# A change to a kernel

A Trainium2 kernel in Tile. Each change is traced through the code before it is run; then its result is given, and at the end why.

## The inputs

From the reference program:

~~~python
D_MODEL = 2048
BATCH = 1
SEQ = 256
DEPTH = 1
HEAD_DIM = 128
ATTN_HEADS = 8
ATTN_KV_HEADS = 2
ATTN_GROUP = ATTN_HEADS // ATTN_KV_HEADS
WINDOW = 128
ATTN_BLOCK = 128
N_BUCKETS = 32
MAX_DISTANCE = 128
DN_HEADS = 8
DN_KEY_DIM = 128
DN_VAL_DIM = 128
CONV_WIDTH = 5
DN_CHUNK = 64
MIX_WIDTH = ATTN_HEADS * HEAD_DIM + DN_HEADS * DN_VAL_DIM
PEER_HEADS = 8
PEER_NKEYS = 128
PEER_EXPERTS = PEER_NKEYS * PEER_NKEYS
PEER_QDIM = 256
PEER_HALF = PEER_QDIM // 2
PEER_TOPK = 16
PEER_BLOCK = 128
DEEPNORM_ALPHA = (2.0 * DEPTH) ** 0.25
DEEPNORM_BETA = (8.0 * DEPTH) ** -0.25
LN_EPS = 1e-5
RMS_EPS = 1e-6
SPLIT_SIZES = (ATTN_HEADS * HEAD_DIM, ATTN_KV_HEADS * HEAD_DIM, ATTN_KV_HEADS * HEAD_DIM,
               DN_HEADS * DN_KEY_DIM, DN_HEADS * DN_KEY_DIM, DN_HEADS * DN_VAL_DIM, DN_HEADS * DN_VAL_DIM,
               2 * DN_HEADS, 2 * DN_HEADS)
IN_WIDTH = int(sum(SPLIT_SIZES))
SPLIT_POINTS = tuple(int(c) for c in np.cumsum(SPLIT_SIZES)[:-1])
def setup_inputs(seed: int = 0) -> dict:
    key = jax.random.key(seed)
    ks = jax.random.split(key, 17)
    f32 = jnp.float32
    nrm = lambda k, shape, scale: jax.random.normal(k, shape, f32) * scale
    x = nrm(ks[0], (BATCH, SEQ, D_MODEL), 1.0)
    w_in = nrm(ks[1], (DEPTH, D_MODEL, IN_WIDTH), D_MODEL ** -0.5)
    conv_w = nrm(ks[2], (DEPTH, CONV_WIDTH, CONV_CH), CONV_WIDTH ** -0.5)
    a_log = jnp.log(jax.random.uniform(ks[3], (DEPTH, 2, DN_HEADS), f32, 1.0, 16.0))
    dt = jnp.exp(jax.random.uniform(ks[4], (DEPTH, 2, DN_HEADS), f32, math.log(1e-3), math.log(1e-1)))
    dt_bias = dt + jnp.log(-jnp.expm1(-dt))
    dn_norm_w = 1.0 + nrm(ks[5], (DEPTH, DN_VAL_DIM), 0.02)
    attn_sink = nrm(ks[6], (DEPTH, ATTN_HEADS), 0.5)
    rel_bias = nrm(ks[7], (N_BUCKETS, ATTN_HEADS), 0.5)
    w_out = nrm(ks[8], (DEPTH, MIX_WIDTH, D_MODEL), MIX_WIDTH ** -0.5 * DEEPNORM_BETA)
    ln1_g = 1.0 + nrm(ks[9], (DEPTH, D_MODEL), 0.02)
    ln1_b = nrm(ks[10], (DEPTH, D_MODEL), 0.02)
    peer_wq = nrm(ks[11], (DEPTH, D_MODEL, PEER_HEADS * PEER_QDIM), D_MODEL ** -0.5)
    peer_keys = nrm(ks[12], (DEPTH, 2, PEER_NKEYS, PEER_HALF), PEER_HALF ** -0.5)
    peer_u = nrm(ks[13], (DEPTH, PEER_EXPERTS, D_MODEL), D_MODEL ** -0.5)
    peer_v = nrm(ks[14], (DEPTH, PEER_EXPERTS, D_MODEL), DEEPNORM_BETA * PEER_HEADS ** -0.5)
    ln2_g = 1.0 + nrm(ks[15], (DEPTH, D_MODEL), 0.02)
    ln2_b = nrm(ks[16], (DEPTH, D_MODEL), 0.02)
    return {"x": x, "w_in": w_in, "conv_w": conv_w, "a_log": a_log, "dt_bias": dt_bias,
            "dn_norm_w": dn_norm_w, "attn_sink": attn_sink, "rel_bias": rel_bias, "w_out": w_out,
            "ln1_g": ln1_g, "ln1_b": ln1_b, "peer_wq": peer_wq, "peer_keys": peer_keys,
            "peer_u": peer_u, "peer_v": peer_v, "ln2_g": ln2_g, "ln2_b": ln2_b}
def setup_inputs(seed=0):
    import zlib
    import numpy as np
    out = dict(_drawn_inputs(seed))
    spreads = {}
    factors = {'dn_norm_w': 7.108, 'attn_sink': 41.436, 'ln2_g': 7.541, 'ln2_b': 7.966, 'rel_bias': 4.424}
    for name, (base, spread) in spreads.items():
        noise = np.random.default_rng([zlib.crc32(name.encode()), seed]).standard_normal(out[name].shape)
        drawn = base * np.exp(spread * noise) if base else spread * noise
        out[name] = __import__('jax').numpy.asarray(drawn.astype(out[name].dtype))
    for name, factor in factors.items():
        out[name] = (out[name] * factor).astype(out[name].dtype)
    return out
~~~

## The kernel

This version passes the check below. Parts that the changes do not touch are left out, as marked.

~~~python
from contextlib import ExitStack
import numpy as np
import concourse.bass as bass
from concourse import mybir
F32 = mybir.dt.float32
F32R = mybir.dt.float32r
BF16 = mybir.dt.bfloat16
F16 = mybir.dt.float16
U32 = mybir.dt.uint32
AF = mybir.ActivationFunctionType
ALU = mybir.AluOpType
AX = mybir.AxisListType
PSUM = bass.MemoryType.PSUM
DRAM = bass.MemoryType.DRAM
P = 128
T = 256
TB = 2
D = 2048
KT = 16
AH = 8
KVH = 2
DH = 8
ALPHA = 2.0 ** 0.25
LN_EPS = 1e-5
RMS_EPS = 1e-6
QK_SCALE = 128.0 ** -0.5
NEG = -1e30
GATE = 2.0 ** 14
NJ = 128
JH = 64
AHEAD = 200
ORDER = [0, 1, 4, 5, 2, 6, 7, 3]
LAST = {3: 0, 6: 4, 7: 7}
GROUP = 8
XP = [(0, 1), (1, 3), (4, 4), (8, 4), (12, 4)]
WAV = [(0, 1), (1, 3), (4, 3), (7, 3), (10, 3), (13, 3)]
WARM = 12
WARM1 = 10
UP = 2
DECAYS = {(1, 1): (2, 3), (2, 1): (3, 4), (3, 1): (4, 5), (3, 4): (5, 6), (4, 1): (6, 8)}
EXPS = {(2, 4): (2, 4), (4, 4): (4, 8)}
DEEP = 8
LATE = 4
HOLD = 4
HELD = 4
JS = [*range(JH, NJ), *range(JH)]
HF = NJ - HELD
CUTS = [[(0, 512, 0), (1024, 1536, 1), (512, 1024, 0), (1536, 2048, 1)],
        [(1664, 2048, 1), (0, 640, 0), (640, 1280, 0), (1280, 1664, 0)]]
def build(tc, a, dbg=None):
    nc = tc.nc
    show = dbg or (lambda *_: None)
    ctx = ExitStack()
    with ctx:
        base = ctx.enter_context(tc.tile_pool(name="base", bufs=1))
        stm = ctx.enter_context(tc.tile_pool(name="stm", bufs=2))
        sml = ctx.enter_context(tc.tile_pool(name="sml", bufs=2))
        psum = ctx.enter_context(tc.tile_pool(name="psum", bufs=4, space=PSUM))
        dram = ctx.enter_context(tc.tile_pool(name="dram", bufs=1, space=DRAM))
        def gps():
            t = psum.tile([P, 512], F32, tag="g", name="gps", bufs=2)
            return t
        turn = [False, 0]
        def fps():
            turn[1] += turn[0]
            return (gps, sps)[turn[1] % 2]()
        def cps():
            t = psum.tile([P, 512], F32, tag="c", name="cps", bufs=4)
            return t
        def sps():
            t = psum.tile([P, 512], F32, tag="s", name="sps", bufs=2)
            return t
        def row(src):
            return bass.AP(tensor=src.tensor, offset=src.offset, ap=[[0, P], [1, D]])
        share = [128]
        depth = [stm, 4]
        def stream(src, w=512, into=None):
            n = src.shape[1]
            raw = stm.tile([P, 1024], F32, tag="raw", name="raw", bufs=3)
            nc.sync.dma_start(raw[:, :n], src)
            parts = []
            for c in range(0, n, w):
                if into:
                    hi, lo = (t[:, c // w] for t in into)
                else:
                    hi = depth[0].tile([P, 512], F32R, tag="hi", name="hi", bufs=depth[1])
                    lo = depth[0].tile([P, 512], F32R, tag="lo", name="lo", bufs=depth[1])
                m = w - share[0]
                with tc.high_priority(offset=AHEAD):
                    nc.scalar.activation(hi[:, :w], raw[:, c:c + w], AF.Copy)
                    nc.vector.tensor_sub(lo[:, :m], raw[:, c:c + m], hi[:, :m].bitcast(F32))
                    if m < w:
                        nc.gpsimd.tensor_sub(lo[:, m:w], raw[:, c + m:c + w], hi[:, m:w].bitcast(F32))
                parts.append((hi, lo))
            return parts
        def stationary(src):
            for half in range(2):
                parts = stream(src[half])
                for k in range(8):
                    hi, lo = parts[k // 4]
                    c = slice(k % 4 * P, k % 4 * P + P)
                    yield half * 8 + k, hi[:, c], lo[:, c]
        def block(src, m2):
            ps = fps()
            for kt, hi, lo in stationary(src):
                big = lambda s, e: nc.tensor.matmul(ps, hi, m2[:, kt].rearrange("p a t -> p (a t)"), start=s, stop=e)
                small = lambda: nc.tensor.matmul(ps[:, :T], lo, m2[:, kt, 0], start=False, stop=False)
                if kt < KT - 1:
                    big(kt == 0, False)
                    small()
                else:
                    small()
                    big(False, True)
            return ps
        def pieces(src, m2):
            ps = fps()
            for kt, hi, lo in stationary(src):
                for i, (w, s) in enumerate(((hi, 0), (hi, 1), (lo, 0))):
                    nc.tensor.matmul(ps[:, :T], w, m2[:, kt, s], start=kt == 0 and i == 0,
                                     stop=kt == KT - 1 and i == 2)
                if kt in (5, 10):
                    yield
            return ps[:, :T]
        def narrow(src, m2):
            gen = pieces(src, m2)
            while True:
                try:
                    next(gen)
                except StopIteration as e:
                    return e.value
        def w_out_mms(acc, parts, p, first, last, tbs=(0, 1)):
            for c, (hi, lo) in enumerate(parts):
                for tb in tbs:
                    r = slice(tb * P, tb * P + P)
                    for j, (n, w) in enumerate(((0, hi), (0, lo), (1, hi))):
                        nc.tensor.matmul(acc[tb], mix2[:, p * 2 + c, n, r], w, start=first and c + j == 0,
                                         stop=last and c == 1 and j == 2)
        def w_out_quarter(q, acc):
            for p in ORDER:
                w_out_mms(acc, stream(a["w_out"][q, p]), p, p == ORDER[0], p == ORDER[-1])
                yield
        def gather(ps, out):
            tmp = uw.tile([P, T], F32, tag="tmp", name="tmp")
            nc.scalar.activation(tmp, ps[:, T:], AF.Copy)
            nc.vector.tensor_add(out, ps[:, :T], tmp)
        ident = base.tile([P, P], F32)
        nc.gpsimd.dma_start(ident, a["c_ident"])
        mhalf = base.tile([P, 4], F32)
        nc.vector.memset(mhalf, -0.5)
        def scales(st):
            mv = sml.tile([P, 2], F32, tag="mv", name="mv")
            nc.vector.bn_aggr(mv, st)
            ve = sml.tile([P, 1], F32, tag="ve", name="ve")
            nc.vector.tensor_scalar_add(ve, mv[:, 1:2], LN_EPS)
            rs = sml.tile([P, 1], F32, tag="rs", name="rs")
            nc.gpsimd.tensor_tensor(rs, ve, mhalf[:, :1], op=ALU.pow)
            nb = sml.tile([P, 1], F32, tag="nb", name="nb")
            nc.vector.scalar_tensor_tensor(nb, mv[:, 0:1], -1.0, rs, op0=ALU.mult, op1=ALU.mult)
            return rs, nb, mv[:, 0:1]
        mpool = ctx.enter_context(tc.tile_pool(name="mpool", bufs=1))
        x2 = mpool.tile([P, KT, 2, T], F32R, tag="m2", name="x2")
        hnat_d = dram.tile([T, D], F32)
        fd = dram.tile([AH, 511], F32)
        fw_d = dram.tile([AH, P, 512], F32)
        lsc = dram.tile([DH, 4, 4, 32, 32], F32)
        xsc = dram.tile([DH, 4, 4, 32, 32], F32)
        V = nc.vector
        G = nc.gpsimd
        with tc.tile_pool(name="mixp", bufs=1) as mixp:
            mix2 = mixp.tile([P, KT, 2, T], F32R)
            with tc.tile_pool(name="fc", bufs=1) as fc, tc.tile_pool(name="fw", bufs=2) as fw:
                def big(name):
                    t = fw.tile([P, 8, P], F32, tag="big", name=name, bufs=4)
                    return t
                def load_x(k, n):
                    raw = big("xr").rearrange("p (k u) t -> p k (u t)", u=2)[:, :n]
                    nc.sync.dma_start(raw, a["xT"][:, k * T:(k + n) * T].rearrange("p (k t) -> p k t", t=T))
                    return k, n, raw
                def split_x(k, n, raw):
                    nc.scalar.activation(x2[:, k:k + n, 0], raw, AF.Copy)
                    nc.vector.tensor_sub(x2[:, k:k + n, 1], raw, x2[:, k:k + n, 0].bitcast(F32))
                rest = fw.tile([P, 512], BF16, tag="c2", name="rest", bufs=5)
# ... lines 183 to 186 left out
                avs = fc.tile([P, TB, KVH, P], F32)
                ba = fc.tile([P, TB, 32], F32)
# ... lines 189 to 191 left out
                for m, (k0, n) in enumerate(WAV):
# ... lines 193 to 197 left out
                    for k, (hi, lo) in enumerate(parts):
                        kt = k0 + k
                        c = slice(0, 288)
                        for tb in range(TB):
                            r = slice(tb * P, tb * P + P)
                            nc.tensor.matmul(pav[tb][:, :288], x2[:, kt, 0, r], hi[:, c], start=kt == 0, stop=False)
                            nc.tensor.matmul(pav[tb][:, :288], x2[:, kt, 0, r], lo[:, c], start=False, stop=False)
# ... lines 205 to 210 left out
                cst = fc.tile([P, 801], F32)
                nc.sync.dma_start(cst, a["consts"])
                sel = fc.tile([96, 32], BF16)
                nc.gpsimd.dma_start(sel, a["c_sel"])
                cut = np.cumsum([0, 16, 16, 2 * P, 120, 3 * P, 1, AH])
                part = [cst[:, i:j] for i, j in zip(cut[:-1], cut[1:])]
                dtb, nea, nw, sink = part[0], part[1], part[5], part[6]
                negm, lvl = (part[i].rearrange("p (n i) -> p n i", i=P) for i in (2, 4))
                tri = fw.tile([P, 2, P], F32, tag="c2", name="tri", bufs=5)
                nc.gpsimd.dma_start(tri, a["c_tri"])
                cw = part[3].rearrange("p (n i) -> p n i", i=5)
                ones = fw.tile([P, P], F32, tag="c2", name="ones", bufs=5)
                V.memset(ones, 1.0)
                relb = fc.tile([33, AH], F32)
                nc.gpsimd.dma_start(relb[:32], a["rel_bias"])
                V.memset(relb[32:33], NEG)
                def gt(name):
                    t = fc.tile([P, TB, 16], F32, name=name)
                    return t
                def gw(name):
                    t = fw.tile([P, TB, 16], F32, tag="t1", name=name, bufs=8)
                    return t
                b16 = lambda t: t[:, None, :].to_broadcast([P, TB, 16])
                beta = gt("beta")
                nc.scalar.activation(beta, ba[:, :, 0:16], AF.Exp, scale=-1.0)
# ... lines 236 to 258 left out
                at = fc.tile([P, DH, 4, P], F32)
                lm = fc.tile([P, DH, 4, P], F32)
                kqs = fc.tile([P, DH, TB, 2, P], F32)
                rvs = fc.tile([P, DH, TB, P], F32)
                brks = fc.tile([P, DH, TB, 2], F32)
                ris = fc.tile([P, DH, 2, TB], F32)
                rqs = fc.tile([P, DH, TB], F32)
                pads = []
                for i in range(2):
                    t = fc.tile([P, T + 4], F32, name=f"pad{i}")
# ... lines 269 to 271 left out
                def decay(h):
                    pd = cps()
                    for m in range(4):
                        r = h * 4 + m
                        nc.tensor.matmul(pd[:, m * P:m * P + P], sel[:, r:r + 1].to_broadcast([96, P]), grow,
                                         start=True, stop=True)
                    for tb in range(TB):
                        for d in range(2):
                            m = tb * 2 + d
                            col = gc[:, tb, d * 8 + h:d * 8 + h + 1]
                            V.scalar_tensor_tensor(at[:, h, m], pd[:, m * P:m * P + P], col, negm[:, d],
                                                   op0=ALU.subtract, op1=ALU.add)
                            if d:
                                V.scalar_tensor_tensor(lm[:, h, m], pd[:, m * P:m * P + P], col, negm[:, 0],
                                                       op0=ALU.subtract, op1=ALU.subtract)
                def decay_exp(h0, h1):
                    nc.scalar.activation(at[:, h0:h1], at[:, h0:h1], AF.Exp)
                    for h in range(h0, h1):
                        nc.scalar.activation(lm[:, h, 1::2], lm[:, h, 1::2], AF.Exp, scale=-1.0)
                split = lambda x: x.rearrange("p (b t) -> p b t", b=TB)
                m4 = lambda t: t.rearrange("p (b d) i -> p b d i", b=TB)
                def conv(i, h, out):
                    pad = pads[(h * 3 + i) % 2]
                    nc.scalar.activation(pad[:, 2:T + 2], narrow(a["wT"][10 + i * 8 + h], x2), AF.Copy)
                    ch = i * 8 + h
                    cv = fw.tile([P, T], F32, tag="t1", name="cv", bufs=8)
                    nc.scalar.activation(cv, pad[:, 0:T], AF.Copy, scale=cw[:, ch, 0:1])
                    for o in range(1, 5):
                        V.scalar_tensor_tensor(cv, pad[:, o:o + T], cw[:, ch, o:o + 1], cv,
                                               op0=ALU.mult, op1=ALU.add)
                    nc.scalar.activation(out, split(cv), AF.Silu)
                def prepare(h):
                    kq = kqs[:, h]
                    vt = fw.tile([P, TB, P], F32, tag="t1", name="vt", bufs=8)
# ... lines 306 to 311 left out
                    ss = fw.tile([P, 2, TB], F32, tag="ss", name="ss")
# ... lines 313 to 328 left out
                    rk = fw.tile([P, TB], F32, tag="rk", name="rk")
# ... lines 330 to 332 left out
                    brk = brks[:, h]
                    G.tensor_tensor(brk, beta[:, :, h::8], ri[:, 0, :, None].to_broadcast([P, TB, 2]), op=ALU.mult)
                    nbrk = fw.tile([P, TB, 2], F32, tag="nbrk", name="nbrk")
                    V.tensor_scalar_mul(nbrk, brk, -1.0)
# ... lines 337 to 343 left out
                    for tb in range(TB):
                        for d in range(2):
                            m = tb * 2 + d
                            V.scalar_tensor_tensor(lm[:, h, m], gr[:, tb, 0], nbrk[:, tb, d:d + 1],
                                                   lm[:, h, m] if d else at[:, h, m], op0=ALU.mult, op1=ALU.mult)
                    V.tensor_mul(m4(at[:, h]), gr[:, :, 1:2].to_broadcast([P, TB, 2, P]), m4(at[:, h]))
                    if h in LAST:
                        h0 = LAST[h]
                        for b in range(4):
                            r = slice(b * 32, b * 32 + 32)
                            nc.sync.dma_start(lsc[h0:h + 1, :, b].rearrange("h m r c -> r (h m) c"),
                                              lm[r, h0:h + 1, :, r].rearrange("r h m c -> r (h m) c"))
                def substitute(h0):
                    hs = slice(h0, h0 + GROUP)
                    n = GROUP * 16
                    rows = lambda t: t[:n].rearrange("p m i -> p (m i)")
                    lp = rows(big("lp")).rearrange("p (r c) -> p r c", c=32)
                    nc.sync.dma_start(lp, lsc[hs].rearrange("h m b r c -> (h m b) r c"))
# ... lines 362 to 367 left out
                    for i in range(1, 32):
                        tv = tm[:, :i * i].rearrange("p (c m) -> p c m", m=i)
                        V.tensor_mul(tv, xp[:, :i, :i].rearrange("p m c -> p c m"),
                                     lp[:, None, :i, i].to_broadcast([n, i, i]))
                        V.tensor_reduce(xp[:, i, :i], tv, axis=AX.X, op=ALU.add)
                        yield
                    nc.sync.dma_start(xsc[hs].rearrange("h m b r c -> (h m b) (r c)"), xf_)
                    for b in range(4):
                        r = slice(b * 32, b * 32 + 32)
                        nc.sync.dma_start(lm[r, hs, :, r].rearrange("r h m c -> r (h m) c"),
                                          xsc[hs, :, b].rearrange("h m r c -> r (h m) c"))
                    yield
                def chain(h):
                    kq, rv, brk = kqs[:, h], rvs[:, h], brks[:, h]
                    lt = lm[:, h]
                    flat = lambda t: t.rearrange("p m i -> p (m i)")
                    quad = lambda t: t.rearrange("p (m i) -> p m i", m=4)
                    def flip(x):
                        pt = cps()
                        for m in range(4):
                            nc.tensor.transpose(pt[:, m * P:m * P + P], x[:, m], ident)
                        nc.scalar.activation(flat(x[:, 4:]), pt, AF.Copy)
                    def off(x, li):
                        pp = cps()
                        for m in range(4):
                            nc.tensor.matmul(pp[:, m * P:m * P + P], lt[:, m], x[:, m], start=True, stop=True)
                        pm = fw.tile([P, 4, P], F32, tag="c2", name="pm", bufs=5)
                        V.tensor_mul(pm, quad(pp), lvl[:, li:li + 1].to_broadcast([P, 4, P]))
                        return pm
                    x0 = big("x0")
                    G.tensor_tensor(x0[:, :4], lt, lvl[:, 2:3].to_broadcast([P, 4, P]), op=ALU.mult)
                    yield
                    pm = off(x0, 0)
                    flip(x0)
                    kd = fw.tile([P, 2, P], F32, tag="t1", name="kd", bufs=8)
                    rb = fw.tile([P, TB, P], F32, tag="t1", name="rb", bufs=8)
                    nb = fw.tile([P, 1], F32, tag="nb", name="nb")
# ... lines 405 to 431 left out
                    vn = fw.tile([P, 4, P], F32, tag="c2", name="vn", bufs=5)
# ... lines 433 to 441 left out
                    st = fw.tile([P, 2, P], F32, tag="t1", name="st", bufs=8)
# ... lines 443 to 449 left out
                    ob = fw.tile([P, TB, P], F32, tag="t1", name="ob", bufs=8)
# ... lines 451 to 453 left out
                    for tb in range(TB):
                        d = 1 - tb
                        nc.scalar.activation(ob[:, tb], pkq[:, tb, 1], AF.Copy,
                                             scale=eg[:, tb, d * 8 + h:d * 8 + h + 1])
                    yield
# ... lines 459 to 464 left out
                    s3 = fw.tile([P, TB], F32, tag="s3", name="s3")
                    for tb in range(TB):
                        po = cps()
                        for d in (tb, 1 - tb):
                            m = tb * 2 + d
                            nc.tensor.matmul(po[:, :P], at[:, h, m], vn[:, m], start=d == tb, stop=d != tb)
                        V.tensor_add(ob[:, tb], po[:, :P], ob[:, tb])
                        nc.scalar.activation(po[:, P:2 * P], ob[:, tb], AF.Square, accum_out=s3[:, tb:tb + 1])
                    yield
                    G.tensor_tensor(s3, s3, ris[:, h, 1], op=ALU.mult)
# ... lines 475 to 477 left out
                    for tb in range(TB):
                        nc.scalar.activation(rv[:, tb], ob[:, tb], AF.Copy, scale=s3[:, tb:tb + 1])
                    yield
                    yield
                    finish(h)
                    yield
                def gate_block(h):
                    zt = fw.tile([P, T], F32, tag="zt", name="zt")
                    nc.scalar.activation(zt, narrow(a["wT"][34 + h], x2), AF.Silu)
                    nc.scalar.activation(mix2[:, 8 + h, 0], zt, AF.Copy)
                    G.tensor_sub(mix2[:, 8 + h, 1], zt, mix2[:, 8 + h, 0].bitcast(F32))
                def finish(h):
                    zt = fw.tile([P, T], F32, tag="zt", name="zt")
                    G.tensor_add(zt, mix2[:, 8 + h, 0].bitcast(F32), mix2[:, 8 + h, 1].bitcast(F32))
                    pot = cps()
                    for tb in range(TB):
                        nc.tensor.transpose(pot[:, tb * P:tb * P + P], rvs[:, h, tb], ident)
                    V.scalar_tensor_tensor(zt, pot[:, :T], nw, zt, op0=ALU.mult, op1=ALU.mult)
                    nc.scalar.activation(mix2[:, 8 + h, 0], zt, AF.Copy)
                    V.tensor_sub(mix2[:, 8 + h, 1], zt, mix2[:, 8 + h, 0].bitcast(F32))
                ka = fc.tile([P, KVH, T], F32)
                def key_block(kv):
                    nc.scalar.activation(ka[:, kv], narrow(a["wT"][8 + kv], x2), AF.Copy)
                def bias_table():
                    oneh = big("oneh").rearrange("p m i -> p (m i)")[:33, :511]
                    nc.gpsimd.dma_start(oneh, a["c_bucket"])
                    pf = cps()
                    nc.tensor.matmul(pf[:AH, :511], relb, oneh, start=True, stop=True)
                    fsb = big("fsb").rearrange("p m i -> p (m i)")[:AH, :511]
                    V.tensor_copy(fsb, pf[:AH, :511])
                    nc.gpsimd.dma_start(fd, fsb)
                    nc.gpsimd.dma_start(fw_d[:, :, :511], bass.AP(tensor=fd.tensor, offset=fd.offset,
                                                                  ap=[[511, AH], [0, P], [1, 511]]))
                def query_block(h):
                    qa = fw.tile([P, T], F32, tag="qa", name="qa")
                    ps = yield from pieces(a["wT"][h], x2)
                    nc.scalar.activation(qa, ps, AF.Copy)
                    yield
                    return qa
                def attend(h, qa):
                    bias = fw.tile([P, 384], F32, tag="bias", name="bias")
                    nc.gpsimd.dma_start(bias, bass.AP(tensor=fw_d.tensor, offset=fw_d.offset + h * P * 512 + 127,
                                                      ap=[[511, P], [1, 384]]))
                    kv = h // 4
# ... lines 522 to 525 left out
                    sc = fw.tile([P, TB, T], F32, tag="sc", name="sc")
# ... lines 527 to 530 left out
                    mx = fw.tile([P, TB], F32, tag="mx", name="mx")
                    V.reduce_max(mx, sc, axis=AX.X)
                    V.tensor_scalar(mx, mx, sink[:, h:h + 1], -1.0, op0=ALU.max, op1=ALU.mult)
                    den = fw.tile([P, TB], F32, tag="den", name="den")
# ... lines 535 to 537 left out
                    es = fw.tile([P, TB], F32, tag="es", name="es")
# ... lines 539 to 549 left out
                    pt = fw.tile([P, 2, T], F32, tag="pt", name="pt", bufs=1)
# ... lines 551 to 558 left out
                def pump(gen, n):
                    for _ in range(n):
                        next(gen, None)
                turn[0] = True
                preps = [prepare(h) for h in range(DH)]
                next(preps[0])
                pg = cps()
                pgc = pg[:, :32].rearrange("p (t h) -> p t h", t=TB)
                pgl = pg[:, 32:64].rearrange("p (t h) -> p t h", t=TB)
                for tb in range(TB):
                    for d in range(2):
# ... lines 570 to 574 left out
                gr3 = fw.tile([P, 3, DH, 4], BF16, tag="c2", name="gr3", bufs=5)
                identb = fw.tile([P, P], BF16, tag="c2", name="identb", bufs=5)
                G.tensor_copy(identb, ident)
                gm = gc.rearrange("p b (d h) -> p h b d", d=2)
                gq = fw.tile([P, TB, 16], F32, tag="c2", name="gq", bufs=5)
# ... lines 580 to 586 left out
                grow = fc.tile([96, P], BF16)
# ... lines 588 to 599 left out
                for h in range(DH + 1):
                    for n, i in enumerate((h, h, h - 1, h - 1, h)):
                        if 0 <= i < DH and (h or n):
                            next(preps[i], None)
                        if (h, n) in DECAYS:
                            for hh in range(*DECAYS[h, n]):
# ... lines 606 to 615 left out
                def pairs():
                    for h in range(0, DH, 2):
                        for _ in zip(chain(h), chain(h + 1)):
                            yield
# ... lines 620 to 624 left out
                def attention():
                    qa = yield from query_block(0)
                    for h in range(AH):
                        gen = attend(h, qa)
                        next(gen)
                        yield
                        if h + 1 < AH:
                            qa = yield from query_block(h + 1)
                        for _ in gen:
                            yield
# ... lines 635 to 647 left out
            with tc.tile_pool(name="lnp", bufs=1) as lnp:
                hx = lnp.tile([P, TB, D], F32)
                nc.gpsimd.dma_start(hx, a["x"].rearrange("(b p) d -> p b d", p=P))
                gb1 = lnp.tile([P, 2, KT], F32)
                nc.gpsimd.dma_start(gb1, a["ln1_gb"])
                hl = [lnp.tile([P, KT, 512], F32R, name=f"hl{n}") for n in range(2)]
                accs += [[cps(), cps()], [cps(), cps()], [sps(), sps()]]
                st = [lnp.tile([P, 4, 6], F32, name=f"st{tb}") for tb in range(TB)]
                h2 = mpool.tile([P, KT, 2, T], F32R, tag="m2", name="h2")
                def drain(tb, q):
                    c = slice(q * 512, q * 512 + 512)
                    V.scalar_tensor_tensor(hx[:, tb, c], hx[:, tb, c], ALPHA, accs[q][tb], op0=ALU.mult, op1=ALU.add)
                    V.bn_stats(st[tb][:, q], hx[:, tb, c])
                def drains(q):
                    for tb in range(TB):
                        drain(tb, q)
                def hold(p):
                    return stream(a["w_out"][3, p], into=[t[:, p * 2:p * 2 + 2] for t in hl])
                def norm1(tb):
                    if tb:
                        pw = sps()
                        for k in range(WARM1):
                            nc.tensor.matmul(pw[:, :P], ident, hx[:, tb, 1536 + k % 4 * P:1664 + k % 4 * P],
                                             start=True, stop=True)
                    rs, nb, _ = scales(st[tb])
                    for q in range(4):
                        y = hx[:, tb, q * 512:q * 512 + 512]
                        nc.scalar.activation(y, y, AF.Identity, scale=rs, bias=nb)
                        pth = cps()
                        pv4 = pth.rearrange("p (k t) -> p k t", k=4)
                        for k in range(4):
                            nc.tensor.transpose(pv4[:, k], hx[:, tb, (q * 4 + k) * P:(q * 4 + k + 1) * P], ident)
                        ht = lnp.tile([P, 4, P], F32, tag="ht", name="ht", bufs=2)
                        for k in range(4):
                            kt = q * 4 + k
                            V.tensor_scalar(ht[:, k], pv4[:, k], gb1[:, 0, kt:kt + 1], gb1[:, 1, kt:kt + 1],
                                            op0=ALU.mult, op1=ALU.add)
                        o = lambda s: h2[:, q * 4:q * 4 + 4, s, tb * P:tb * P + P]
                        nc.scalar.activation(o(0), ht, AF.Copy)
                        V.tensor_sub(o(1), ht, o(0).bitcast(F32))
                    nc.gpsimd.dma_start(hnat_d[tb * P:tb * P + P], hx[:, tb])
                for _ in w_out_quarter(1, accs[1]):
                    pass
                drains(0)
                held = {}
                for n, _ in enumerate(w_out_quarter(2, accs[2])):
                    if n >= 8 - HOLD:
                        held[ORDER[len(held)]] = hold(ORDER[len(held)])
                drains(1)
                for tb in range(TB):
                    for n, p in enumerate(ORDER):
                        if p not in held:
                            held[p] = hold(p)
                        w_out_mms(accs[3], held[p], p, n == 0, n == 7, (tb,))
                    if tb == 0:
                        drains(2)
                    drain(tb, 3)
                    norm1(tb)
        show("hnat", hnat_d)
        up = ctx.enter_context(tc.tile_pool(name="up", bufs=1))
        slots = [up.tile([P, JH, T], F32, name="slots0")]
        slot = lambda j: slots[j // JH][:, j % JH]
        iota = up.tile([P, P], F16)
        nc.gpsimd.dma_start(iota, a["c_iota"])
        it = up.tile([P, T], F16)
        jt = up.tile([P, T], F16)
        gp = up.tile([P, T, 2], F16)
        iota16 = iota[:, None, :16].to_broadcast([P, 16, 16])
        rctx = ExitStack()
        deep = rctx.enter_context(tc.tile_pool(name="deep", bufs=1))
        uw = rctx.enter_context(tc.tile_pool(name="uwr", bufs=2))
        rt = rctx.enter_context(tc.tile_pool(name="rt", bufs=2))
        keys = rt.tile([P, 2, P], F32, tag="keys", name="keys", bufs=1)
        nc.gpsimd.dma_start(keys, a["keysT"])
        rout = [[rt.tile([P, 8, 16], F32, tag=f"r{n}{tb}", name="rout", bufs=1) for n in "ijg"] for tb in range(TB)]
        scs = {}
        def q_block(h, part):
            qt = rt.tile([P, T], F32, tag="qt", name="qt", bufs=3)
            gather(block(a["wq"][h * 2 + part], h2), qt)
            return h, part, qt
        def score(h, part, qt):
            if part == 0:
                scs[h] = [cps(), None]
            pss = scs[h][0]
            for tb in range(TB):
                nc.tensor.matmul(pss[:, (tb * 2 + part) * P:(tb * 2 + part + 1) * P], qt[:, tb * P:tb * P + P],
                                 keys[:, part], start=True, stop=True)
            if part == 1:
                sc = rt.tile([P, TB, 2, P], F32, tag="sc", name="sc", bufs=8)
                nc.scalar.activation(sc.rearrange("p a b c -> p (a b c)"), pss, AF.Copy)
                scs[h][1] = sc
        def top16(src, val, idx, w):
            V.max(val[:, 0:8], src)
            V.max_index(idx[:, 0:8], val[:, 0:8], src)
            V.match_replace(w, val[:, 0:8], src, -3.0e38)
            V.max(val[:, 8:16], w)
            V.max_index(idx[:, 8:16], val[:, 8:16], w)
        def route(h):
            sc = scs[h][1]
            for tb in range(TB):
                sv = rt.tile([P, 2, 16], F32, tag="sv", name="sv")
                si = rt.tile([P, 2, 16], U32, tag="si", name="si")
                w = rt.tile([P, 256], F32, tag="w", name="w")
                for part in range(2):
                    top16(sc[:, tb, part], sv[:, part], si[:, part], w[:, :P])
                yield
                cd = rt.tile([P, 16, 16], F32, tag="cd", name="cd")
                V.tensor_add(cd, sv[:, 0, :, None].to_broadcast([P, 16, 16]),
                             sv[:, 1, None, :].to_broadcast([P, 16, 16]))
                ti = rt.tile([P, 3, 16], U32, tag="ti", name="ti")
                top16(cd.rearrange("p a b -> p (a b)"), rout[tb][2][:, h], ti[:, 0], w)
                V.tensor_single_scalar(ti[:, 1], ti[:, 0], 4, op=ALU.logical_shift_right)
                V.tensor_single_scalar(ti[:, 2], ti[:, 0], 15, op=ALU.bitwise_and)
                ab = rt.tile([P, 2, 16], F16, tag="ab", name="ab")
                V.tensor_copy(ab, ti[:, 1:3])
                sf = rt.tile([P, 2, 16], F16, tag="sf", name="sf")
                V.tensor_copy(sf, si)
                yield
                oh = rt.tile([P, 2, 16, 16], F16, tag="oh", name="oh")
                for part in range(2):
                    V.tensor_tensor(oh[:, part], ab[:, part, :, None].to_broadcast([P, 16, 16]), iota16,
                                    op=ALU.is_equal)
                    V.tensor_tensor(oh[:, part], oh[:, part], sf[:, part, None, :].to_broadcast([P, 16, 16]),
                                    op=ALU.mult)
                    V.tensor_reduce(rout[tb][part][:, h], oh[:, part], axis=AX.X, op=ALU.add)
                yield
        def gates(tb):
            gv = rout[tb][2]
            b8 = lambda x: x.to_broadcast([P, 8, 16])
            top = rt.tile([P, 8, 1], F32, tag="top", name="top")
            V.tensor_copy(top, gv[:, :, 0:1])
            V.tensor_tensor(gv, gv, b8(top), op=ALU.subtract)
            nc.scalar.activation(gv, gv, AF.Exp)
            sm = rt.tile([P, 8], F32, tag="sm", name="sm")
            V.tensor_reduce(sm, gv, axis=AX.X, op=ALU.add)
            V.reciprocal(sm, sm)
            V.tensor_tensor(gv, gv, b8(sm[:, :, None]), op=ALU.mult)
            show(f"ri{tb}", rout[tb][0])
            show(f"rj{tb}", rout[tb][1])
            show(f"rg{tb}", gv)
            pr = cps()
            for n in range(3):
                nc.tensor.transpose(pr[:, n * P:n * P + P], rout[tb][n].rearrange("p h s -> p (h s)"), ident)
            r = slice(tb * P, tb * P + P)
            V.tensor_copy(it[:, r], pr[:, 0:P])
            V.tensor_copy(jt[:, r], pr[:, P:2 * P])
            pg = pr[:, 2 * P:3 * P]
            V.tensor_scalar_mul(gp[:, r, 0], pg, GATE)
            V.scalar_tensor_tensor(gp[:, r, 1], pg, GATE, gp[:, r, 0], op0=ALU.mult, op1=ALU.subtract)
        def spread(stage):
            j0 = JH if stage else 0
            for t0 in range(0, T, 8):
                pgm = cps()
                for u0 in range(t0, t0 + 8, 4):
                    ts = slice(u0, u0 + 4)
                    oa = uw.tile([P, 4, P], F16, tag="oa", name="oa")
                    V.tensor_tensor(oa, iota[:, None, :].to_broadcast([P, 4, P]),
                                    it[:, ts, None].to_broadcast([P, 4, P]), op=ALU.is_equal)
                    ob = uw.tile([P, 4, JH], F16, tag="obb", name="obb")
                    V.tensor_tensor(ob, iota[:, None, j0:j0 + JH].to_broadcast([P, 4, JH]),
                                    jt[:, ts, None].to_broadcast([P, 4, JH]), op=ALU.is_equal)
                    gb = uw.tile([P, 4, 2, JH], F16, tag="gb", name="gb")
                    for n in range(2):
                        nc.gpsimd.tensor_tensor(gb[:, :, n], ob, gp[:, ts, n:n + 1].to_broadcast([P, 4, JH]),
                                                op=ALU.mult)
                    for t in range(4):
                        o = (u0 - t0 + t) * JH
                        for n in range(2):
                            nc.tensor.matmul(pgm[:, o:o + JH], oa[:, t], gb[:, t, n], start=n == 0, stop=n == 1)
                dst = slots[stage][:, :, t0:t0 + 8].rearrange("p j t -> p t j")
                pvw = pgm.rearrange("p (t j) -> p t j", t=8)
                if stage:
                    V.tensor_scalar_mul(dst, pvw, 1 / GATE)
                else:
                    V.scalar_tensor_tensor(dst, pvw, 1 / GATE, dst, op0=ALU.mult, op1=ALU.mult)
                yield
        def u_block(j):
            ps = block(a["u"][j], h2)
            act = uw.tile([P, T], F32, tag="act", name="act")
            gather(ps, act)
            if j < JH:
                nc.scalar.activation(slot(j), act, AF.Gelu)
            else:
                nc.scalar.activation(act, act, AF.Gelu)
                nc.gpsimd.tensor_tensor(slot(j), slot(j), act, op=ALU.mult)
        def blocks():
            last = None
            for h in range(8):
                for part in range(2):
                    q = q_block(h, part)
                    if last:
                        score(*last)
                    last = q
                    yield
            for j in range(NJ):
                u_block(j)
                if j == 0:
                    score(*last)
                done[0] = j + 1
                yield
        done = [0]
        turn[:] = True, 0
        share[0] = 256
        work = blocks()
        next(work), next(work), next(work)
        depth[:] = deep, DEEP
        for h in range(8):
            for n, _ in enumerate(route(h)):
                if n != 3:
                    next(work)
        for tb in range(TB):
            gates(tb)
            next(work)
        rctx.close()
        depth[:] = stm, 4
        vw = ctx.enter_context(tc.tile_pool(name="vw", bufs=2))
        sctx = ExitStack()
        sp2 = sctx.enter_context(tc.tile_pool(name="sp2", bufs=1))
        uctx = ExitStack()
        uw = uctx.enter_context(tc.tile_pool(name="uw", bufs=2))
        slots.append(sp2.tile([P, JH, T], F32, name="slots1"))
        share[0] = 0
        for _ in spread(1):
            next(work)
        while done[0] < JH:
            next(work)
        for _ in spread(0):
            next(work, None)
        for _ in work:
            pass
        show("slots0", slots[0])
        show("slots1", slots[1])
        uctx.close()
        tail = mpool.tile([P, 4, D], F32, tag="m2", name="tail")
        share[0] = 0
        acc = [[gps(), gps(), sps(), sps()], [cps() for _ in range(4)]]
        st = [vw.tile([P, 4, 6], F32, name=f"st{tb}", bufs=1) for tb in range(TB)]
        def weights(j, wh, wl):
            nc.scalar.activation(wh, slot(j), AF.Copy)
            nc.vector.tensor_sub(wl, slot(j), wh.bitcast(F32))
            return wh, wl
        def v_mms(j, n, tb, w, m, last=False):
            r = slice(tb * P, tb * P + P)
            for i, (x, y) in enumerate(((0, 0), (0, 1), (1, 0))):
                nc.tensor.matmul(acc[tb][n], w[x][:, r], m[y], start=j == JS[0] and i == 0,
                                 stop=last and i == 2)
        def held_part(j, half):
            n = JS.index(j) - HF
            return stream(a["v"][j, half], into=[hv[:, n, half * 2:half * 2 + 2, k] for k in range(2)])
        def load_tail():
            for _ in range(8):
                yield
            for k in range(2):
                for n in range(2):
                    nc.sync.dma_start(tail[:, n], hnat_d[n * P:n * P + P]) if k == 0 else None
                    yield
                for n in range(2, 4):
                    nc.sync.dma_start(tail[:, n], row(a["ln2" if k else "ln1"][n - 2]))
                    yield
                if k == 0:
                    for n, op in ((2, ALU.mult), (3, ALU.add)):
                        for c in range(0, D, 1024):
                            nc.gpsimd.tensor_tensor(tail[:, 0:2, c:c + 1024], tail[:, 0:2, c:c + 1024],
                                                    tail[:, n:n + 1, c:c + 1024].to_broadcast([P, TB, 1024]), op=op)
                    for _ in range(16):
                        yield
        tails = load_tail()
        held = {j: [] for j in JS[HF:]}
        hw = {}
        for nj, j in enumerate(JS[:HF]):
            if nj == JH:
                sctx.close()
                hp = ctx.enter_context(tc.tile_pool(name="hp", bufs=1))
                hv = hp.tile([P, HELD, 4, 2, 512], F32R)
                ht = hp.tile([P, HELD, 2, T], F32R)
            w = weights(j, vw.tile([P, T], F32R, tag="wh", name="wh"), vw.tile([P, T], F32R, tag="wl", name="wl"))
            parts = stream(a["v"][j, 0]) + stream(a["v"][j, 1])
            for n in range(4):
                for tb in range(TB):
                    v_mms(j, n, tb, w, parts[n])
            next(tails, None)
            back = HF - 1 - nj
            if back % 3 == 0 and back // 3 < 2 * HELD:
                n = 2 * HELD - 1 - back // 3
                jj = JS[HF + n // 2]
                held[jj] += held_part(jj, n % 2)
                if n % 2:
                    hw[jj] = weights(jj, ht[:, n // 2, 0], ht[:, n // 2, 1])
        def finish_columns(tb, c0, c1, rs, nb, pool):
            y = tail[:, tb, c0:c1]
            g, b = tail[:, 2, c0:c1], tail[:, 3, c0:c1]
            if pool:
                nc.scalar.activation(y, y, AF.Identity, scale=rs, bias=nb[0])
                nc.gpsimd.tensor_tensor(y, y, g, op=ALU.mult)
                nc.gpsimd.tensor_tensor(y, y, b, op=ALU.add)
            else:
                V.scalar_tensor_tensor(y, y, nb[1], g, op0=ALU.subtract, op1=ALU.mult)
                V.scalar_tensor_tensor(y, y, rs, b, op0=ALU.mult, op1=ALU.add)
            (nc.scalar if tb and pool else nc.sync).dma_start(a["out"][tb * P:tb * P + P, c0:c1], y)
# ... lines 947 to 956 left out
def _masks():
    i = np.arange(P)
    r, c = i[:, None], i[None, :]
    f = np.float32
    tri = np.stack([r <= c, r >= c], 1).astype(f)
    neg = np.where(tri > 0, f(0), f(NEG)).astype(f)
    lvl = np.stack([((r // (2 * b) == c // (2 * b)) & (r // b > c // b)).astype(f) for b in (32, 64)]
                   + [(r // 32 == c // 32).astype(f)], 1)
    return tri, neg, lvl
def _bucket():
    oh = np.zeros((33, 511), np.float32)
    for n in range(511):
        rel = n - 255
        d = abs(rel)
        if d > 128:
            oh[32, n] = 1.0
        else:
            k = d if d < 8 else min(15, 8 + sum(d >= t for t in (12, 16, 23, 32, 46, 64, 91)))
            oh[k + (16 if rel > 0 else 0), n] = 1.0
    return oh
def _blocks(w):
    n = w.shape[1] // P
    return w.reshape(2, KT // 2, P, n, P).transpose(3, 0, 2, 1, 4).reshape(n, 2, P, 1024)
def layout(inputs):
# ... lines 981 to 984 left out
    tri, neg, lvl = _masks()
    row = lambda t: np.broadcast_to(t.reshape(1, -1), (P, t.size))
    consts = [row(i["dt_bias"]), row(i["a_log"]), neg,
              i["conv_w"][0].reshape(5, 24, P).transpose(2, 1, 0), lvl, i["dn_norm_w"], row(i["attn_sink"])]
    r = {
# ... lines 990 to 1007 left out
        "c_sel": np.tile(np.eye(32, dtype=np.float32), (3, 1)).astype(ml_dtypes.bfloat16),
        "c_iota": np.tile(np.arange(P, dtype=np.float32), (P, 1)).astype(np.float16),
    }
    return {k: np.ascontiguousarray(v) for k, v in r.items()}
def kernel(**inputs):
# ... lines 1013 to 1017 left out
    a = {k: nc.dram_tensor(k, v.shape, mybir.dt.from_np(v.dtype), kind="ExternalInput").ap()
         for k, v in arrays.items()}
    a["out"] = nc.dram_tensor("out", (T, D), F32, kind="ExternalOutput").ap()
# ... lines 1021 to 1025 left out
~~~

## The check

Each version is built for the chip and then run in the instruction-level simulator with its race detector on. The run must end, and the outputs must be finite and agree with the reference within bounds. A version can fail by a data race, a semaphore race, a deadlock, NaN or inf, wrong values, a read of memory that it has not written, or a refusal by the build. The simulator fills memory that was never written with NaN and refuses most reads of bytes that still belong to an earlier tile. Tile gives a tile its slot at its first write; tiles of one tag take their slots in the order in which the code first writes them, while other ready work may be reordered; a deadlock over slots is found when the kernel is built. The race detector takes semaphore waits and drains, with what follows from them, as order. Queue order serves between TensorE's matmuls and transposes, except in the row-tile case below; on another engine it does not order a compute instruction's write after an earlier compute instruction's read, whatever the distance. It also counts as data races, when nothing orders them, two engines on one PSUM bank and 32-partition quadrant, reads included; two matmuls from different row tiles of one tiling mode into one bank and quadrant; and two Pool instructions in which different Q7 cores both read or both write the same 16 partitions, the cores being counted from each operand's start partition. A wait on an engine's compute instruction covers its earlier compute instructions. Most reads of SBUF or PSUM bytes last written under another tensor's name are refused, padding included.

## Change 1, to the kernel above

~~~diff
--- before.py
+++ after.py
@@ -711,7 +711,9 @@
         nc.gpsimd.dma_start(iota, a["c_iota"])
         it = up.tile([P, T], F16)
         jt = up.tile([P, T], F16)
-        gp = up.tile([P, T, 2], F16)
+        gp = up.tile([P, 2, T], F16)
+        twin = up.tile([P, P, 2], F16)
+        V.tensor_copy(twin, iota[:, :, None].to_broadcast([P, P, 2]))
         iota16 = iota[:, None, :16].to_broadcast([P, 16, 16])
         rctx = ExitStack()
         deep = rctx.enter_context(tc.tile_pool(name="deep", bufs=1))
@@ -792,30 +794,28 @@
             V.tensor_copy(it[:, r], pr[:, 0:P])
             V.tensor_copy(jt[:, r], pr[:, P:2 * P])
             pg = pr[:, 2 * P:3 * P]
-            V.tensor_scalar_mul(gp[:, r, 0], pg, GATE)
-            V.scalar_tensor_tensor(gp[:, r, 1], pg, GATE, gp[:, r, 0], op0=ALU.mult, op1=ALU.subtract)
+            V.tensor_scalar_mul(gp[:, 0, r], pg, GATE)
+            V.scalar_tensor_tensor(gp[:, 1, r], pg, GATE, gp[:, 0, r], op0=ALU.mult, op1=ALU.subtract)
         def spread(stage):
             j0 = JH if stage else 0
             for t0 in range(0, T, 8):
                 pgm = cps()
-                for u0 in range(t0, t0 + 8, 4):
-                    ts = slice(u0, u0 + 4)
-                    oa = uw.tile([P, 4, P], F16, tag="oa", name="oa")
-                    V.tensor_tensor(oa, iota[:, None, :].to_broadcast([P, 4, P]),
-                                    it[:, ts, None].to_broadcast([P, 4, P]), op=ALU.is_equal)
-                    ob = uw.tile([P, 4, JH], F16, tag="obb", name="obb")
-                    V.tensor_tensor(ob, iota[:, None, j0:j0 + JH].to_broadcast([P, 4, JH]),
-                                    jt[:, ts, None].to_broadcast([P, 4, JH]), op=ALU.is_equal)
-                    gb = uw.tile([P, 4, 2, JH], F16, tag="gb", name="gb")
+                pair = lambda x, n: x.rearrange("p (g u) -> p g u", u=2)[:, :, None, :].to_broadcast([P, 4, n, 2])
+                ts = slice(t0, t0 + 8)
+                oa = uw.tile([P, 4, P, 2], F16, tag="oa", name="oa")
+                V.tensor_tensor(oa, twin[:, None].to_broadcast([P, 4, P, 2]), pair(it[:, ts], P), op=ALU.is_equal)
+                ob = uw.tile([P, 4, JH, 2], F16, tag="obb", name="obb")
+                V.tensor_tensor(ob, twin[:, None, j0:j0 + JH].to_broadcast([P, 4, JH, 2]), pair(jt[:, ts], JH),
+                                op=ALU.is_equal)
+                gb = uw.tile([P, 2, 4, JH, 2], F16, tag="gb", name="gb")
+                for n in range(2):
+                    V.tensor_tensor(gb[:, n], ob, pair(gp[:, n, ts], JH), op=ALU.mult)
+                for t in range(8):
                     for n in range(2):
-                        nc.gpsimd.tensor_tensor(gb[:, :, n], ob, gp[:, ts, n:n + 1].to_broadcast([P, 4, JH]),
-                                                op=ALU.mult)
-                    for t in range(4):
-                        o = (u0 - t0 + t) * JH
-                        for n in range(2):
-                            nc.tensor.matmul(pgm[:, o:o + JH], oa[:, t], gb[:, t, n], start=n == 0, stop=n == 1)
-                dst = slots[stage][:, :, t0:t0 + 8].rearrange("p j t -> p t j")
-                pvw = pgm.rearrange("p (t j) -> p t j", t=8)
+                        nc.tensor.matmul(pgm[:, t * JH:t * JH + JH], oa[:, t // 2, :, t % 2],
+                                         gb[:, n, t // 2, :, t % 2], start=n == 0, stop=n == 1)
+                dst = slots[stage][:, :, t0:t0 + 8]
+                pvw = pgm.rearrange("p (t j) -> p j t", t=8)
                 if stage:
                     V.tensor_scalar_mul(dst, pvw, 1 / GATE)
                 else:
@@ -869,9 +869,12 @@
         share[0] = 0
         for _ in spread(1):
             next(work)
+            if done[0] < JH:
+                next(work)
         while done[0] < JH:
             next(work)
         for _ in spread(0):
+            next(work, None)
             next(work, None)
         for _ in work:
             pass
~~~

### Trace

1. The hunks, in order.
 - `gp` becomes `[P, 2, T]` F16, the same 1024 B. `twin` `[P, P, 2]` F16 is new in pool `up`, 512 B, written by VectorE from `iota`.
 - `gates` writes `gp[:, 0, r]` and `gp[:, 1, r]`.
 - `spread` handles 8 tokens per build: `oa` `[P,4,P,2]`, `ob` `[P,4,JH,2]`, `gb` `[P,2,4,JH,2]`. The products move from Pool to VectorE. The matmul operands step by 2 elements, and the evacuation reads PSUM as `p j t`.
 - The driver gets a guarded second `next(work)` in `spread(1)` and a second `next(work, None)` in `spread(0)`.

2. Is `twin` written before its first read, under its own name? `V.tensor_copy(twin, iota[:, :, None]...)` follows the DMA of `iota` in the code, and Tile orders that dependency. Every read in `spread` comes later. Element (j, u) holds j for both u. This is sound.

3. Does the `gp` layout agree on both sides? The writer puts the high part in `gp[:, 0, r]` and the remainder in `gp[:, 1, r]`, each 128 columns for one tb. The reader takes `gp[:, n, ts]`, 8 columns, viewed by `pair` as g=4, u=2, then broadcast to `[P,4,64,2]`. Token t0+2g+u lands at (g, u). For t=5 the matmul takes `[t // 2]`=2 and `[t % 2]`=1, which is token t0+5. The match holds for t=0 and t=7 as well.

4. Are the operands legal? `oa[:, t // 2, :, t % 2]` is 128 partitions by 128 elements of step 2, inside one tile. `gb[:, n, t // 2, :, t % 2]` is 64 elements of step 2. Partitions come from dim 0 throughout. VectorE's `is_equal` and `mult` operands are all in SBUF with three free dims. A pgm output of 8·64 fp32 fills exactly 2048 B, one bank.

5. Is the has_written state sound? Each t issues n=0 with `start=True`, then n=1 with `stop`, over 64 private columns. The next t's start clears the bank's bits, but the previous column group is already finished and its data stays. The order t, then n, keeps each pair adjacent, so no group is cut.

6. Evacuation: `pvw = pgm.rearrange("p (t j) -> p j t", t=8)` is `[P,64,8]`, and `dst = slots[stage][:, :, t0:t0 + 8]` is also `[P,64,8]`. Stage 0 has one PSUM input and one SBUF input, which keeps to the single PSUM tensor input allowed on VectorE. The elements correspond as before.

7. Does the schedule of blocks keep its meaning? `blocks()` yields 16 times for queries, then once per j. Before `spread(1)` there are 3 calls. Each `route` gives 6 yields with n=3 skipped, so 8·5=40 calls. The gates add 2. That is 45 calls, and `done[0]` = 45−16 = 29.
 - The old loop made 32 calls, to 61, then the `while` reached 64. No j ≥ 64 ran before `spread(1)` ended.
 - New, trip 1 (t0=0): 29→31. Trip 17: 61→63. Trip 18 (t0=136): the first call reaches 64 and the guard stops the second.
 - Trip 19 (t0=144): the unguarded `next(work)` runs `u_block(64)`.

8. What does `u_block(64)` read? The branch `nc.gpsimd.tensor_tensor(slot(j), slot(j), act, op=ALU.mult)` uses `slots[1][:, 0]`, all 256 token columns. By trip 19 the stage-1 spread has written columns 0 to 151. Columns 152 to 255 have no writer under `slots1`, so the instruction reads unwritten bytes. Later trips then overwrite those columns and lose the activation. The last trip (32) runs j=77. This fault does not depend on scheduling, since the reader precedes the writer in traced order.

9. The second loop: `spread(0)` multiplies into slots0, whose j<64 Gelu values were finished before it. Extra `next(work, None)` calls only touch j ≥ 64 in slots1. With done at 78 after `spread(1)`, 50 blocks remain, and the None default covers exhaustion. This loop closes.

10. Space during `spread`. The growth is 2·(1024+512+1024)+512 = 5632 B per partition. In bytes, padded to 32:
 - base: ident 512 + mhalf 32 = 544.
 - stm: raw 3·4096 + hi 4·2048 + lo 4·2048 = 28672.
 - sml: 4 tags·2·32 = 256.
 - mpool: 16·2·256·4 = 32768.
 - up: 65536+256+512+512+1024+512 = 68352.
 - vw: wh 2048 + wl 2048 + st 2·96 = 4288.
 - sp2: 65536.
 - uw: tmp 2048 + act 2048 + oa 4096 + obb 2048 + gb 4096 = 14336.
 - Sum: 544+28672+256+32768+68352+4288+65536+14336 = 214752.

11. The limit: the Trainium skill's SBUF page gives 224 KiB active less 16 KiB descriptor scratch, about 208 KiB = 212992 B. The new total is 1760 B over. The old total was 214752−5632 = 209120, which fits. Left-out lines could only add.

12. Do all of those pools stand together? `rctx.close()` has already freed `deep`, `uwr` and `rt`. `vw` is opened before `sp2` and `uw` and stays open past both, so a nested layout holds its 4288 B beneath them. Without `vw` the total would be 210464 and would fit, so the refusal rests on an open pool keeping its range. The later phase with `hp` (73728 B) sums to 208608 and fits.

13. Weighing. Two faults stand: the space overflow during `spread(1)`, met at the build, and the premature `u_block(64)`, certain in the simulator if the build goes through. The build comes first, so a refusal for lack of SBUF space is the forecast. The read of unwritten slots1 columns is the next most likely first failure.

Verdict before the run: the build refuses it (chance of passing: 2 in 100).

### Result

The version was refused by the build.

~~~text
ValueError: Not enough space for pool "uw" with 14 kb per partition, max_allocated=0 in MemoryType.SB. There was 12.125 kb per partition left
  Pool allocated at kernel.py:867
  line 1025, in kernel: build(tc, a)
  line 54, in build: with ctx:
~~~

## Trying a fix

Steps 10 and 11 found the overflow: `uw` asks 14 kb, 14336 B, where 12.125 kb, 12416 B, remain. A repair must free 1920 B; one slot for `gb` frees 2048. Step 8's early `u_block(64)` would come next, so both calls in `spread(1)` get the guard.

~~~diff
--- before.py
+++ after.py
@@ -808,5 +808,5 @@
                 V.tensor_tensor(ob, twin[:, None, j0:j0 + JH].to_broadcast([P, 4, JH, 2]), pair(jt[:, ts], JH),
                                 op=ALU.is_equal)
-                gb = uw.tile([P, 2, 4, JH, 2], F16, tag="gb", name="gb")
+                gb = uw.tile([P, 2, 4, JH, 2], F16, tag="gb", name="gb", bufs=1)
                 for n in range(2):
                     V.tensor_tensor(gb[:, n], ob, pair(gp[:, n, ts], JH), op=ALU.mult)
@@ -869,7 +869,7 @@
         share[0] = 0
         for _ in spread(1):
-            next(work)
-            if done[0] < JH:
-                next(work)
+            for _ in range(2):
+                if done[0] < JH:
+                    next(work)
         while done[0] < JH:
             next(work)
~~~

`uw` now asks 12288 B of 12416, which leaves 128 B. With one `gb` slot the next trip's products wait for the previous trip's matmuls, which need nothing later, so no deadlock over slots should follow. `done[0]` stops at 64 until `spread(1)` has filled slots1, and the 64 remaining blocks fit the 32 trips of `spread(0)`. The remaining risk is an operand form, such as the four-dimensional broadcasts or the stepped matmul operands, which the refusal hid. Chance of passing: 85 in 100.

The patched version passed the check.

The run confirms that `uw` fits with one `gb` slot and that the patched version passes the check; it was not run on a chip. Both hunks cure for the check: memory is freed, and no product reads unfilled `slots1`. Given up are the two trips' overlap on `gb` and the blocks from j=64 inside `spread(1)`. One slot for `oa` would also free 2048 B. The guard was not tested alone.

## Why change 1 failed

A pool must fit in what the pools still open leave per partition, and each tag counts once for each of its `bufs`; the Trainium skill's SBUF page gives the roughly 208 KiB usable. Before the change, four-token tiles kept `uw` at 9216 B. The second fault's rule is that a read must follow the write of its bytes: the old loop's single call per trip kept j ≥ 64 out of `spread(1)`.

On a chip. The build refuses this version, so no program exists and nothing reaches a chip.

The trace in hindsight. The forecast was right. Steps 10 to 12 decided it: the sum over pools still open. Step 11 is slightly off in "The new total is 1760 B over"; the message gives 14336 − 12416 = 1920 B. The printed pools sum to 200416 B without `uw`, leaving 12576 B, so 160 B are unaccounted for. The other totals in steps 11 and 12 leave out these 160 B as well; those for the space during `spread` still fit with 160 B added. The second fault, `u_block(64)` at trip 19 with columns 152 to 255 unwritten, follows from the code but was not run; the patched version's `if done[0] < JH` guard on both calls removes it.

To carry over. When a change enlarges a tile or adds one, add up each tag times its `bufs` together with every pool still open at that point, and compare with the roughly 208 KiB per partition.
